# A change to a kernel

A Trainium2 kernel in raw Bass. Each change is traced through the code before it is run; then its result is given, and at the end why.

## The inputs

From the reference program:

~~~python
D_MODEL = 1024
BATCH = 1
SEQ = 256
DEPTH = 2
ATTN_HEADS = 8
ATTN_HEAD_DIM = 64
ATTN_WIDTH = ATTN_HEADS * ATTN_HEAD_DIM
IDX_HEADS = 4
IDX_HEAD_DIM = 64
MAX_TOPK = 256
Q_BLOCK = 128
HGRN_HEADS = 4
HGRN_KEY_DIM = 128
HGRN_VAL_DIM = 128
HGRN_F_WIDTH = HGRN_HEADS * HGRN_KEY_DIM
HGRN_WIDTH = HGRN_HEADS * HGRN_VAL_DIM
HGRN_CHUNK = 64
D_FF = -(-8 * D_MODEL // (3 * 256)) * 256
ROPE_THETA = 10000.0
EPS = 1e-6
IN_WIDTHS = (ATTN_WIDTH, ATTN_WIDTH, ATTN_WIDTH,
             IDX_HEADS * IDX_HEAD_DIM, IDX_HEAD_DIM, IDX_HEADS,
             HGRN_F_WIDTH, HGRN_F_WIDTH, HGRN_WIDTH, HGRN_WIDTH,
             D_MODEL, D_MODEL)
D_IN = sum(IN_WIDTHS)
DEPTH_2 = 1
D_MIX = D_MODEL
ATTN_WIDTH_2 = D_MIX // 2
HEAD_DIM = 64
N_HEADS = ATTN_WIDTH_2 // HEAD_DIM
CONV_WIDTH = D_MIX - ATTN_WIDTH_2
CONV_GROUPS = CONV_WIDTH // HEAD_DIM
CONV_K = 31
D_IN_2 = 3 * ATTN_WIDTH_2 + N_HEADS + 2 * CONV_WIDTH
D_FF_2 = int(math.ceil((8 * D_MODEL / 3) / 256) * 256)
def setup_inputs(seed=0):
    out = dict(first_inputs(seed))
    for name, value in second_inputs(seed + 1).items():
        if name != "x":
            out[name + "_2"] = value
    return out
def setup_inputs(seed=0):
    import zlib
    import numpy as np
    out = dict(_drawn_inputs(seed))
    spreads = {}
    factors = {'norm_mix': 4.07,
     'norm_ffn': 4.4,
     'q_norm': 8.0,
     'k_norm': 8.0,
     'hgrn_norm': 8.0,
     'hgrn_lower_bound': 6.234,
     'conv_b_2': 64.0,
     'conv_ln_g_2': 37.312,
     'conv_ln_b_2': 200.0,
     'mix_pre_g_2': 13.019,
     'mix_post_g_2': 34.224,
     'ffn_pre_g_2': 27.312,
     'ffn_post_g_2': 36.6,
     'ada_b_2': 4.0}
    for name, (base, spread) in spreads.items():
        noise = np.random.default_rng([zlib.crc32(name.encode()), seed]).standard_normal(out[name].shape)
        drawn = base * np.exp(spread * noise) if base else spread * noise
        out[name] = __import__('jax').numpy.asarray(drawn.astype(out[name].dtype))
    for name, factor in factors.items():
        out[name] = (out[name] * factor).astype(out[name].dtype)
    return out
~~~

## The kernel

This version passes the check below. Parts that the changes do not touch are left out, as marked.

~~~python
import math
from contextlib import ExitStack
import numpy as np
import concourse.bass as bass
from concourse import mybir
F32 = mybir.dt.float32
F32R = mybir.dt.float32r
I32 = mybir.dt.int32
U8 = mybir.dt.uint8
ALU = mybir.AluOpType
ACT = mybir.ActivationFunctionType
AX = mybir.AxisListType.X
P = 128
D = 1024
T = 256
NT = T // P
KC = D // P
DH = 64
H = 8
IH = 4
TOPK = 64
RH = 4
CH = 64
# ... lines 24 to 29 stand in the diff
TAKEN = -3e38
LEVELS = (1, 2, 4, 8, 16, 32, 64)
LEVEL_BANK = (2, 3, 1, 2, 3, 0, 1, 2)
RAW = 6
SPL = 3
UC = 256
COLS = {}
for _name, _n in (("norm_mix", 16), ("norm_ffn", 16), ("hgrn_norm", 2), ("lb", 8), ("mix_pre", 8), ("mix_post", 8),
                  ("ffn_pre", 8), ("ffn_post", 8), ("ada_b", 48), ("conv_b", 4), ("ln_g", 4), ("ln_b", 4),
                  ("c", 8), ("conv_w", 4 * CONV_K), ("b_f", 1)):
    COLS[_name] = (sum(n for _, n in COLS.values()), _n)
NPAR = sum(n for _, n in COLS.values())
CCOLS = {"ident": (0, 128), "vis": (128, 256), "inv": (384, 32), "eps": (416, 1)}
NCON = 417
W_AQ, W_AK, W_AV, W_IQ, W_IK, W_HQ, W_HF, W_HI, W_HG, W_GA, W_GB = (
    0, 512, 1024, 1536, 1792, 1860, 2372, 2884, 3396, 3908, 4932)
IKW = DH + IH
V_Q, V_K, V_V, V_F, V_VAL, V_GATE = 0, 512, 1024, 1536, 1544, 2056
PADW = T + CONV_K - 1
# ... lines 49 to 79 left out
UOUT = {b: min(n for n, u in enumerate(UNITS) if u[0] in ("out", "tout") and u[1] == b) for b in range(3)}
# ... lines 81 to 96 left out
NTH_NORM = {1: 0, 3: 1, 4: 2, 5: 3}
# ... lines 98 to 109 left out
    count, bank, last, out, free_at = {"act": 0, "dve": 0, "gu": 0}, 0, {}, [], []
# ... lines 111 to 135 left out
def build(nc, a, out):
    base = (nc.sbuf_base + 31) // 32 * 32
    def at(name, shape, dt, off_kb):
        return nc.alloc_sbuf_tensor_at(name, shape, dt, offset=base + int(off_kb * 1024))[:]
# ... lines 140 to 143 left out
    hh = at("h_hi", [P, KC, T], F32R, 104)
# ... lines 145 to 191 left out
    qsq = at("qk_square", [P, NT, 512], F32, 183)
    rot = at("rope_term", [P, NT, 512], F32, 187)
    rope_w = at("rope_work", [P, 5, NT, 32], F32, 187)
    lbt = at("lb_tmp", [P, 4, RH], F32, 189)
    ada_raw = [at(f"ada_raw{i}", [P, 2048], F32, 144 + 8 * i) for i in range(2)]
    ada_sum = at("ada_sum", [P, 4, UC], F32, 128)
    ada_h = at("ada_sum_hi", [P, 4, UC], F32R, 132)
    ada_l = at("ada_sum_lo", [P, 4, UC], F32R, 136)
    mod_term = at("modulation_term", [P, 4, P], F32, 140)
    posi = at("pos_i", [P, NT], I32, 189.5)
    posf = at("pos_f", [P, NT], F32, 190)
    mskf = at("level_masks_in", [P, len(LEVELS) * P], F32, 191)
    sg = [at(f"silu_g{i}", [P, 512], F32, 183 + 2 * i) for i in range(2)]
    gu = at("gu", [P, 512], F32, 187)
    gu_h = [at(f"gu_hi{i}", [P, 2, T], F32R, 189 + 2 * i) for i in range(2)]
# ... lines 207 to 213 stand in the diff
    lfa = at("f_abs", [8, T], F32, 152)
    lfm = at("f_min", [8, T], F32, 153)
    y2 = at("y2", [P, KC, T], F32, 128)
    ytmp = at("y2_term", [P, 2, T], F32, 136)
    x_tm = xT.rearrange("p (j c) t -> p j (c t)", j=4)
    hn2 = at("h_norm_third", [P, KC, T], F32, 128)
    yg = at("y_gained", [P, 4, 512], F32, 136)
    gain_row = [at("mixer_gain_row", [P, 2, 512], F32, 144), at("ffn_gain_row", [P, 2, 512], F32, 152)]
    xn = at("x_tm_normed", [P, 4, 512], F32, 167)
    gain_diag = at("gain_diagonal", [P, KC, P], F32, 160)
    top = [base + 199 * 1024]
    def small(name, shape, dt=F32):
        t = nc.alloc_sbuf_tensor_at(name, shape, dt, offset=top[0])[:]
        top[0] += (int(np.prod(shape[1:])) * (1 if dt == U8 else 4) + 31) // 32 * 32
        return t
# ... lines 229 to 257 left out
    def pc(name, i=0, n=1):
        o = COLS[name][0] + i
        return par[:, o:o + n]
    S = [nc.alloc_psum_tensor(f"stream{i}", [P, 512], F32)[:] for i in range(4)]
    A = [nc.alloc_psum_tensor(f"steps{i}", [P, 512], F32)[:] for i in range(4)]
    sem = nc.alloc_semaphore
    class Event:
        def __init__(self, name, n=1):
            self.sem, self.n, self.seen = sem(name), n, 0
        def at(self, b, i=0):
            return self.sem, b * self.n + i + 1
        def upto(self, b):
            return self.sem, (b + 1) * self.n
# ... lines 271 to 273 left out
        def step(self):
            self.count += 1
            self.last = (self.sem, self.count)
            return self.sem, 1
        def mark(self, event):
            event.seen += 1
            self.last = (event.sem, event.seen)
            return event.sem, 1
# ... lines 282 to 290 left out
    ones_set, cact_set = Event("ones_set"), Event("cact_set")
    rope_arg, rope_trig, lb_exp, lb_set, lb_max = (Event(n) for n in ("rope_arg", "rope_trig", "lb_exp", "lb_set", "lb_max"))
    n_sq, n_ms, n_rs, n_hn, n_hi, n_lo = (Event(n, k) for n, k in (
        ("norm_squares", 4), ("norm_sum", 1), ("norm_rstd", 1), ("norm_out", 4), ("norm_hi", 4), ("norm_lo", 4)))
    n_fold, p_fold = Event("norm_squares_folded", 4), Event("post_squares_folded", 4)
    p_sq, p_ms, p_rs = Event("post_squares", 4), Event("post_sum"), Event("post_rstd")
    x_hi, x_lo, n_rt, rt_set = Event("x_gained_hi", 4), Event("x_gained_lo", 4), Event("rstd_turned"), Event("rstd_of_token_set")
    sg_silu, d_part = Event("gate_silu_set", 2), Event("down_part", 3)
    x_new = Event("x_updated", 4)
    y_copied = Event("y2_copied", 4)
    x2_new = Event("x2_updated", 4)
    g_diag, g_row, g_set = Event("gain_diagonals_set"), Event("gain_rows", 2), Event("gain_rows_set", 2)
    x_turned, x_set, o_sq2, o_rs2 = Event("x_turned", 4), Event("x_tm_set", 4), Event("out_squares", 4), Event("out_rstd", 2)
    x_scaled, x_sq2, x_ms2 = Event("x_tm_scaled_by_act", 2), Event("x_tm_squares"), Event("x_tm_mean_squares")
    p_part, x_rs, x_norm, h_turned = Event("out_part", 3), Event("x_tm_rstd"), Event("x_tm_normed_set", 2), Event("h_turned", 4)
    ada_hi, ada_lo = sem("ada_hi"), sem("ada_lo")
    ada_read = Event("modulation_read", len(ADA_GROUPS))
    evac["mod"] = ada_read.sem
    gains_set, ones_rounded = Event("gains_set"), Event("ones_rounded")
    sh_hi, sh_lo, v_sig, g_silu = (Event(n) for n in ("shift_hi", "shift_lo", "value_gate_set", "shifted_silu_set"))
    i_rot, i_t, iT_set = Event("index_rotated", 2), Event("index_transposed", 2), Event("index_T_set", 2)
    s_mm, s_relu, s_used, s_sel = (Event(n, k) for n, k in (
        ("score_products", 2), ("score_relu", 2), ("relu_used", 2), ("selected", 2)))
    qk_sq, qk_ss, qk_rs, qk_rot, qk_t, qkT_set = (Event(n, k) for n, k in (
        ("qk_squares", 2), ("qk_sums", 2), ("qk_rstd", 2), ("qk_rotated", 2), ("qk_transposed", 4), ("qkT_set", 4)))
    a_lg, a_mx, a_ex, a_pt, a_pte, a_pv, a_y, a_yt, a_hi, a_lo = (Event(n, k) for n, k in (
        ("logits", 8), ("row_max_set", 2), ("probs_set", 2), ("probs_transposed", 6), ("probsT_set", 6),
        ("attended", 2), ("y_scaled", 2), ("y_transposed", 2), ("ya_hi_set", 2), ("ya_lo_set", 2)))
    r_k, r_m, r_lv, r_o, r_sq, r_var, r_rs, r_y, r_hi, r_lo, r_free, r_copy = (
        Event(n, k) for n, k in (
            ("keys_set", 1), ("decayed", 8),
            ("pair_products", 10), ("recurrence_out", 2), ("o_squares", 2), ("o_sum", 2), ("o_rstd", 2),
            ("yh_set", 1), ("yh_hi_set", 1), ("yh_lo_set", 1), ("pairs_taken", 5), ("blocks_copied", 3)))
    k_long, k_pack = Event("keys_decayed", 6), Event("keys_packed", 7)
    flip_set = Event("reversed_ident_set")
    r_back, r_back_set = Event("values_turned_back"), Event("values_reversed")
    r_diag, m_half = Event("diagonals_taken", 2), Event("merge_half", 2)
    g_sig, g_scaled = Event("gates_set", 2), Event("gates_scaled", 3)
    f_act, q_act, hg_act = Event("forget_set", 2), Event("hgrn_q_set", 2), Event("hgrn_gate_set", 2)
    g_mix, g_hi, g_lo = Event("mixed", 4), Event("mixed_hi", 4), Event("mixed_lo", 4)
# ... lines 331 to 337 stand in the diff
        Event(n, k) for n, k in (
            ("f_parts", 1), ("cum_set", 1), ("conv_folded", 1), ("conv_sum", 1), ("conv_mean", 1),
            ("conv_centred", 1), ("conv_squares", 1), ("conv_var", 1), ("conv_rstd", 1), ("conv_affine", 4),
            ("conv_silu", 4), ("conv_hi_set", 4), ("conv_lo_set", 4)))
    def name_of(m):
        return UNITS[m][2]
    def unit(b, name):
        return next(m for m, u in enumerate(UNITS) if u[1] == b and u[2] == name and u[0] in ("tm", "tw", "fm"))
    def ncols(m):
        return {"down": UC, "merge": UC, "tout": UC}.get(UNITS[m][0], UNITS[m][4])
    def held(m):
        return 2048 if UNITS[m][0] in ("down", "merge", "tout") else (4 if UNITS[m][0] == "tw" else KC) * ncols(m)
    def bank(m, i=0):
        return S[BANKS[m][0][i]]
    def evacuated(m):
        return evac[evac_engine(UNITS[m])], BANKS[m][2]
    HEAD_ORDER = (0, 2, 1, 3, 4, 6, 5, 7)
    conv_bank = bank(UOUT[2] + 3)
    turn_bank = [bank(UOUT[2] + j) for j in range(3)]
    y_bank = [A[1], turn_bank[0]]
    row_bank = [turn_bank[1:3], [turn_bank[2], conv_bank]]
# ... lines 359 to 423 left out
    def _(pe):
# ... lines 425 to 459 left out
        def stream(count, before=None, between=None):
            for _ in range(count):
# ... lines 462 to 476 left out
                h_h, h_l = (xg_h, xg_l) if scaled_after(UNITS[m]) and kind in ("gate", "up") else (xs_h, xs_l) if shifted(UNITS[m]) else (hh, hl)
# ... lines 478 to 483 left out
                if kind == "tm":
                    for t in range(NT):
                        ts = slice(P * t, P * t + P)
                        for k in range(KC):
                            ready(k)
                            dst = bank(m)[:, UC * t:UC * t + w]
                            pe.matmul(dst, hh[:, k, ts], hi[:, k, :], start=k == 0, stop=False)
                            pe.matmul(dst, hl[:, k, ts], hi[:, k, :], start=False, stop=False)
                            mm = pe.matmul(dst, hh[:, k, ts], lo[:, k, :], start=False, stop=k == KC - 1)
# ... lines 493 to 537 left out
        def half_unit(n):
# ... lines 539 to 545 left out
            for k in range(KC):
                ws = (slice(None), k, slice(P * n, P * n + P))
                mm = three(bank(m)[:, T * n:T * n + T], hi[ws], lo[ws], hh[:, k, :], hl[:, k, :], k == 0, k == KC - 1)
# ... lines 549 to 573 left out
        def normed(ni, pairs=range(4)):
            return {2 * j: [n_lo.at(NTH_NORM[ni], j)] for j in pairs}
        def gained(ni, pairs=range(4)):
            return {2 * j: [x_lo.at(ni, j)] for j in pairs}
# ... lines 578 to 584 left out
        def attend(b, qt, free):
# ... lines 586 to 590 left out
            for n, h in enumerate(HEAD_ORDER):
                if (b, qt, n) == (2, 1, 4):
                    yield
# ... lines 594 to 602 left out
            yield
# ... lines 604 to 611 left out
            yield
            if (b, qt) == (2, 1):
# ... lines 614 to 621 left out
                for half in range(2):
                    yield
# ... lines 624 to 631 left out
                yield
                return
            pv = B[2] if qt == 0 else B[0]
            for h in range(H):
                if h % (4 // (qt + 1)) == 0:
                    pe.wait_ge(*a_pte.at(b, (0, 2)[qt] + h // (4 // (qt + 1))))
                for s in range(qt + 1):
                    mm = pe.matmul(pv[:, DH * h:DH * h + DH], prT[:, h, s, :], v[:, s, DH * h:DH * h + DH],
                                   start=s == 0, stop=s == qt)
            mm.then_inc(a_pv.sem, 1)
            yield
            pe.wait_ge(*a_y.at(b, qt))
            dst = B[3] if qt == 0 else B[1]
            for c in range(4):
                mm = pe.transpose(dst[:, P * c:P * c + P], ytm[:, qt, P * c:P * c + P], ident)
            mm.then_inc(a_yt.sem, 1)
            yield
        def last_chunk():
# ... lines 650 to 661 stand in the diff
            pe.wait_ge(*g_diag.at(i))
            if i == 0:
                pe.wait_ge(*x_set.at(0, 2))
            for c in range(KC):
                mm = pe.matmul(row_bank[i][c // 4][:, P * (c % 4):P * (c % 4) + P], ones, gain_diag[:, c, :], start=True, stop=True)
                if c % 4 == 3:
                    mm.then_inc(g_row.sem, 1)
        def turn_x(j):
            for c in range(4):
                mm = pe.transpose(A[j][:, P * c:P * c + P], xT[:, 4 * (j % 2) + c, P * (j // 2):P * (j // 2) + P],
                                  ident)
            mm.then_inc(x_turned.sem, 1)
        def turn_h(half):
            pe.wait_ge(*x_norm.at(0, half))
            pe.wait_ge(*x_scaled.at(0, half))
            for k in range(4 * half, 4 * half + 4):
                for t in range(NT):
                    mm = pe.transpose(A[k // 2][:, T * (k % 2) + P * t:T * (k % 2) + P * t + P],
                                      xn[:, 2 * t + half, P * (k % 4):P * (k % 4) + P], ident)
                if k % 2:
                    mm.then_inc(h_turned.sem, 1)
        def high_parts_first():
            m = cur[0]
            cur[0] += 1
            pe.wait_ge(*lo_at(m))
            for e, c in BANKS[m][1]:
                pe.wait_ge(evac[e], c)
            hi = wh[m % SPL].rearrange("p (k n) -> p k n", k=KC)
# ... lines 690 to 697 stand in the diff
                pe.wait_ge(*n_lo.at(NTH_NORM[5], j))
                for n, k in pairs:
                    out, ws = bank(m)[:, T * n:T * n + T], (slice(None), k, slice(P * n, P * n + P))
                    mm = pe.matmul(out, hi[ws], hl[:, k, :], start=False, stop=k == KC - 1, skip_group_check=True)
            mm.then_inc(unit_done, 1)
        def feed_forward(b):
            if b == 2:
                turn_h(0)
                turn_h(1)
                high_parts_first()
                stream(1)
                pe.wait_ge(*g_set.upto(1))
                stream(3 * FS - 2)
                return
            stream(1, gained(2 * b + 1))
# ... lines 713 to 721 left out
        def first_unit():
# ... lines 723 to 725 left out
            for k in range(4):
                if k % 2 == 0:
                    pe.wait_ge(*x_hi.at(0, k // 2))
                for t in range(NT):
                    pe.matmul(bank(0, t)[:, 0:w], hh[:, k, P * t:P * t + P], hi[:, k, :], start=k == 0, stop=False)
# ... lines 731 to 736 left out
            for k in range(4):
                for t in range(NT):
                    mm = pe.matmul(bank(0, t)[:, 0:w], hh[:, k, P * t:P * t + P], lo[:, k, :], start=False, stop=False)
            mm.then_inc(unit_done, 1)
            cur[0] = 1
        def mixer(b):
# ... lines 743 to 789 left out
            second = attend(b, 1, [a_lo.at(b, 0)])
            next(second)
            stream(1)
            next(second)
            stream(1)
            next(second)
            stream(1)
            next(second)
# ... lines 798 to 863 left out
        stream(6)
        pe.wait_ge(*c_rows.at(0))
        pe.wait_ge(*x_set.upto(0))
        first = attend(2, 0, [evacuated(unit(2, "k1"))])
        second = attend(2, 1, [a_pte.at(2, 1)])
        taps = last_chunk()
        next(first)
        stream(1)
        next(first)
        stream(1)
        next(second)
        pe.wait_ge(*evacuated(unit(2, "v1")))
        next(first)
        next(taps)
        next(first)
# ... lines 879 to 890 stand in the diff
        mm.then_inc(c_var.sem, 1)
        next(second)
        stream(2)
        gain_rows(0)
        stream(2)
        gain_rows(1)
        feed_forward(2)
    @block.scalar
    def _(act):
        lane = Lane("act_lane")
        cur = [0]
        act.dma_start(par, a["params"]).then_inc(gains_in, 16)
        load_x(act, 0)
        load_x(act, 2)
        act.preload_act_table_set("natural_log_exp_and_others")
        def f(out_, in_, func, **kw):
            return act.activation(out_, in_, func, **kw)
        def split(m):
# ... lines 909 to 914 left out
            f(wh[m % SPL][:, 0:n], raw[m % RAW][:, 0:n], ACT.Copy).then_inc(split_hi, 1)
        def step():
            cur[0] += 1
# ... lines 918 to 932 left out
        def rstd(dst, src, n, ev_in, ev_out, load=True):
# ... lines 934 to 936 left out
            f(dst, src, ACT.Ln, scale=1.0 / n, bias=eps[0:dst.shape[0], :]).then_inc(*lane.step())
            act.wait_ge(*lane.last)
            f(dst, dst, ACT.Exp, scale=-0.5).then_inc(*lane.mark(ev_out))
        def shift_hi(i):
            f(xs_h[:, :, T:T + 2], mod[:, 3 * i, :].unsqueeze(2).broadcast_to([P, KC, 2]), ACT.Copy).then_inc(*lane.mark(sh_hi))
        def shifted_in(dst, m, func, event):
            act.wait_ge(*evacuated(m))
            for c in range(2):
                ins = f(dst[:, c, :], dst[:, c, :], func, bias=sbias[:, 0, c:c + 1])
                ins.then_inc(*(lane.mark(event) if c else lane.step()))
        def gained_hi(ni, g, j):
            dst = hh if ni in (0, 2) else xg_h if ni < 4 else xs_h[:, :, 0:T]
            for k in (2 * j, 2 * j + 1):
                ins = f(dst[:, k, :], xT[:, k, :], ACT.Copy, scale=g(k))
# ... lines 951 to 953 left out
        def normed_hi(ni):
            for j in range(4):
                act.wait_ge(*n_hn.at(NTH_NORM[ni], j))
                if ni < 4:
                    f(hh[:, 2 * j:2 * j + 2, :], hn[:, 2 * j:2 * j + 2, :], ACT.Copy).then_inc(*lane.mark(n_hi))
                else:
                    for k in (2 * j, 2 * j + 1):
                        ins = f(hh[:, k, :], hn[:, k, :], ACT.Identity, bias=mod[:, 3 * (ni - 4), k:k + 1])
                        ins.then_inc(*(lane.mark(n_hi) if k % 2 else lane.step()))
        def diagonal_gains(i):
            for c in range(KC):
                ins = f(gain_diag[:, c, :], ident, ACT.Copy, scale=gain[:, 2 + i, c:c + 1])
                ins.then_inc(*(lane.mark(g_diag) if c == KC - 1 else lane.step()))
        def rows_in(i):
            for n in range(2):
                act.wait_ge(*g_row.at(i, n))
                f(gain_row[i][:, n, :], row_bank[i][n], ACT.Copy).then_inc(*lane.mark(g_set))
        def x_turned_in(j):
            act.wait_ge(*x_turned.at(0, j))
            f(x_tm[:, j, :], A[j], ACT.Copy).then_inc(*lane.mark(x_set))
        def row_factor(dst, sums, rest, t, event):
            act.wait_ge(*lane.last)
            f(rest[:, t:t + 1], sums[:, 2 * t:2 * t + 1], ACT.Identity, scale=1.0 / D, bias=eps).then_inc(*lane.step())
            act.wait_ge(*lane.last)
            f(dst[:, t:t + 1], sums[:, 2 * t + 1:2 * t + 2], ACT.Ln, scale=1.0 / D, bias=rest[:, t:t + 1]).then_inc(*lane.step())
            act.wait_ge(*lane.last)
            f(dst[:, t:t + 1], dst[:, t:t + 1], ACT.Exp, scale=-0.5).then_inc(*lane.mark(event))
        def out_squares(j, ready):
            act.wait_ge(*ready)
            f(hn2[:, 2 * j:2 * j + 2, :].rearrange("p c t -> p (c t)"), A[j], ACT.Square, accum_out=den[:, 0, j:j + 1])\
                .then_inc(*lane.mark(o_sq2))
        def out_factor(t):
            row_factor(rs_t, den[:, 0, 0:4], den[:, 1, 0:2], t, o_rs2)
        def x_squares(j):
            act.wait_ge(*x2_new.at(0, j))
            f(hn2[:, 2 * j:2 * j + 2, :].rearrange("p c t -> p (c t)"), x_tm[:, j, :], ACT.Square, accum_out=sum_x[:, j:j + 1])\
                .then_inc(*(lane.mark(x_sq2) if j == 3 else lane.step()))
        def mixer_out():
            out_squares(0, p_part.at(0, 0))
# ... lines 993 to 1002 stand in the diff
            act.wait_ge(*lane.last)
            f(rs_x, rs_x, ACT.Exp, scale=-0.5).then_inc(*lane.mark(x_rs))
            act.wait_ge(*lane.last)
            for j in (2, 3):
                f(xn[:, j, :], x_tm[:, j, :], ACT.Copy, scale=rs_x[:, 1:2]).then_inc(*lane.mark(x_scaled))
            for j in range(4):
                if j == 2:
                    act.wait_ge(*h_turned.at(0, 2))
                    for k in (4, 5):
                        f(hn2[:, k, :], A[2][:, T * (k % 2):T * (k % 2) + T], ACT.Identity, scale=gain[:, 1, k:k + 1],
# ... lines 1013 to 1019 stand in the diff
            act.preload_act_table_set("natural_log_exp_and_others")
            for j in range(4):
                out_squares(j, d_part.at(2, j) if j < 3 else (unit_done, len(UNITS)))
                if j % 2:
                    out_factor(j // 2)
        def attend(b, qt):
            n_s = P * (qt + 1)
            B = A
            act.wait_ge(*a_mx.at(b, qt))
            for h in range(H):
                scale = qsc[:, H * qt + h:H * qt + h + 1] if b < 2 else SCALE
                ins = f(pr[:, h, 0:n_s], pr[:, h, 0:n_s], ACT.Exp, scale=scale, bias=mx[:, qt, h:h + 1],
                        accum_out=den[:, qt, h:h + 1])
                if h == H - 1:
                    ins.then_inc(*lane.mark(a_ex))
                else:
                    ins.then_inc(*lane.step())
            yield
            n_b = 2 * (qt + 1)
            for i in range(n_b):
# ... lines 1040 to 1044 left out
                f(dst, B[i].rearrange("p (n q) -> p n q", n=4), ACT.Copy).then_inc(*lane.mark(a_pte))
            yield
            if (b, qt) == (2, 1):
                for half in range(2):
                    act.wait_ge(*y_yt.at(0, half))
                    f(ya_h[:, 2 * half:2 * half + 2, P:2 * P], y_bank[half][:, 0:256].rearrange("p (c q) -> p c q", c=2), ACT.Copy)\
                        .then_inc(*lane.mark(y_hi))
                yield
# ... lines 1053 to 1055 left out
            f(ya_h[:, :, P * qt:P * qt + P], src, ACT.Copy).then_inc(*lane.mark(a_hi))
            yield
        def feed_forward(b):
            if b < 2:
                f(ones_r, ones, ACT.Copy).then_inc(*lane.mark(ones_rounded))
            for i in range(FS):
# ... lines 1062 to 1078 left out
                f(gu_h[i % 2].rearrange("p c t -> p (c t)"), gu, ACT.Copy).then_inc(f_hi.sem, 1)
                lane.last = f_hi.at(b, i)
                if b < 2 and i - 1 in ADA_STEPS:
                    for j in ADA_GROUPS[ADA_STEPS.index(i - 1)]:
# ... lines 1083 to 1086 left out
                        f(ada_h[:, j % 4, :], ada_sum[:, j % 4, :], ACT.Copy).then_inc(ada_hi, 1)
# ... lines 1088 to 1090 left out
        def wide_evac(dst, c=0):
            for t in range(NT):
                how = dict(scale=rs_t[:, t:t + 1]) if scaled_after(UNITS[here()]) else {}
                ins = f(dst[:, t, :], bank(here(), t)[:, c:c + dst.shape[2]], ACT.Copy, **how)
                ins.then_inc(*(emptied() if t == NT - 1 else lane.step()))
        def mixer(b, x_ready):
            gain_of = lambda k: pc("norm_mix", 8 * b + k)
# ... lines 1098 to 1124 left out
            f(rs_t, A[3][:, 0:2 * P].rearrange("p (t n) -> p n t", t=NT)[:, 0, :], ACT.Copy).then_inc(*lane.mark(rt_set))
            act.wait_ge(*lane.last)
            for t in range(NT):
                f(iq[:, t, :], bank(here(), t)[:, 0:UC], ACT.Copy, scale=rs_t[:, t:t + 1]).then_inc(*lane.step())
            wide_evac(ikw[:, :, 0:IKW], UC)
            split_ahead()
            if b == 0:
                f(cact, pc("c", 0, 8), ACT.Silu).then_inc(*lane.mark(cact_set))
            for j in range(2):
# ... lines 1134 to 1137 left out
                else:
                    for i, (dst, src) in enumerate(((iqT.rearrange("p c t -> p (c t)"), A[1]), (ikT, A[2][:, 0:T]))):
                        act.wait_ge(*i_t.at(b, i))
                        f(dst, src, ACT.Copy).then_inc(*lane.mark(iT_set))
# ... lines 1142 to 1167 left out
            for i in range(2):
                act.wait_ge(*qk_t.at(b, i))
                f(qT[:, 2 * i:2 * i + 2, :].rearrange("p c t -> p (c t)"), A[2 + i], ACT.Copy).then_inc(*lane.mark(qkT_set))
# ... lines 1171 to 1174 left out
            for j in range(2):
                tick()
                for i in range(2 * (1 - j)):
                    act.wait_ge(*qk_t.at(b, 2 + i))
                    f(kT[:, 2 * i:2 * i + 2, :].rearrange("p c t -> p (c t)"), A[i], ACT.Copy)\
                        .then_inc(*lane.mark(qkT_set))
            first, second = attend(b, 0), attend(b, 1)
# ... lines 1182 to 1200 left out
            next(second)
            tick()
            next(second)
            tick()
            def pack(i):
                h = 2 ** i
                for t in range(NT):
                    src, dst = (x.rearrange("p c (n two h) -> p c n two h", two=2, h=h)[:, :, :, t, :] for x in (hk[:, t], kp[i % 2]))
                    ins = f(dst, src, ACT.Copy)
                    ins.then_inc(*(lane.mark(k_pack) if t else lane.step()))
            tick()
            next(second)
# ... lines 1213 to 1218 left out
            def copied(i, rows, t, n):
                h = 2 ** i
                where = 2 * h * n + h
                return f(AT[rows, :, t, where:where + h],
                         level_bank(i)[rows, :, 64 * t + h * n:64 * t + h * n + h], ACT.Copy)
            for i in range(8):
# ... lines 1225 to 1230 left out
                if i % 2:
                    unit_in()
                    f(gates.pop(0), b2(here()), ACT.Copy).then_inc(*emptied())
                if i == 1:
                    act.wait_ge(*r_back.at(b))
                    f(v_back, A[0], ACT.Copy).then_inc(*lane.mark(r_back_set))
                if i < 5:
                    continue
# ... lines 1239 to 1248 left out
                else:
                    f(AT[:, :, 2, :], level_bank(i), ACT.Copy).then_inc(*lane.mark(r_copy))
# ... lines 1251 to 1258 left out
            for i in range(2):
                act.wait_ge(*r_var.at(b, i))
                f(halves[i], A[i], ACT.Ln, scale=1.0 / P, bias=eps).then_inc(*lane.step())
# ... lines 1262 to 1266 left out
            f(gb[:, 6:8, :], b2(here()), ACT.Copy).then_inc(*emptied())
            act.wait_ge(*r_y.at(b))
            f(yh_h, scr, ACT.Copy).then_inc(*lane.mark(r_hi))
# ... lines 1270 to 1272 left out
            for j in range(4):
                tick()
                act.wait_ge(*g_mix.at(b, j))
                f(hh[:, 2 * j:2 * j + 2, :].rearrange("p c t -> p (c t)"), mixa[j % 2], ACT.Copy).then_inc(*lane.mark(g_hi))
            for j in range(4):
                step()
                act.wait_ge(*evacuated(UOUT[b] + j))
                gained_hi(2 * b + 1, lambda k: pc("norm_ffn", 8 * b + k), j)
                if j < 3:
                    split_ahead()
                square(2 * b + 1, j)
            split_ahead()
            feed_forward(b)
        def qk_rstd(b, i):
            rstd(qss[:, i, :], qss[:, i, :], DH, qk_ss.at(b, i), qk_rs, load=b == 0 and i == 0)
        mixer(0, lambda j: (x_in[j], 16))
        mixer(1, lambda j: x_new.at(0, j))
        act.wait_ge(*gains_set.at(0))
        shift_hi(0)
        for j in range(4):
            act.wait_ge(*x_new.at(1, j))
            gained_hi(4, lambda k: gain[:, 0, k:k + 1], j)
            if j:
                square(4, j - 1)
        square(4, 3)
# ... lines 1298 to 1307 stand in the diff
        tick(2)
        act.preload_act_table_set("natural_log_exp_and_others")
        unit_in()
        z = bank(here())[0:8, 0:T]
        bf = pc("b_f")[0:8, :]
        f(lfa, z, ACT.Abs, bias=bf).then_inc(*lane.step())
        act.wait_ge(*lane.last)
        f(lfa, lfa, ACT.Exp, scale=-1.0).then_inc(*lane.step())
        act.wait_ge(*lane.last)
        f(lfa, lfa, ACT.Ln, bias=1.0).then_inc(*lane.mark(c_f))
        tick()
        unit_in()
        act.wait_ge(*v_set.at(0))
        f(sgate, b2(here()), ACT.Sigmoid).then_inc(*emptied())
        tick()
        act.wait_ge(ada_done, 2 * ADA_LAYER)
        f(qa[DH:DH + H], ident[DH:DH + H, DH:DH + H].unsqueeze(2).broadcast_to([H, H, T]), ACT.Copy).then_inc(*lane.step())
        act.wait_ge(*c_cum.at(0))
        f(ka[DH:DH + H], lfa.unsqueeze(1).broadcast_to([H, H, T]), ACT.Copy, scale=-1.0 / SCALE).then_inc(*lane.mark(c_rows))
        act.wait_ge(*n_lo.upto(NTH_NORM[4]))
        for i, dst in enumerate((qa, ka)):
            for j in range(2):
                step()
                unit_in()
                for n in range(2):
                    ins = f(dst[0:DH, 4 * j + n:4 * j + 4:2, :], b2(here())[DH * n:DH * n + DH], ACT.Copy)
                    ins.then_inc(*(emptied() if n else lane.step()))
                split_ahead()
                if not (i and j):
                    diagonals(2 * i + j)
                if i == 0:
                    if j == 0:
                        act.wait_ge(*x_turned.upto(0))
                    x_turned_in(2 * j)
                    x_turned_in(2 * j + 1)
        first, second = attend(2, 0), attend(2, 1)
        next(first)
        for j in range(2):
            step()
            unit_in()
# ... lines 1348 to 1359 stand in the diff
        f(rs, conv_bank[:, T:2 * T], ACT.Copy, scale=1.0 / 512).then_inc(*lane.mark(c_mu))
        act.wait_ge(*c_cen.at(0))
        f(scr, cv, ACT.Square).then_inc(*lane.mark(c_sq))
        next(second)
        rstd(rs, conv_bank[:, 0:T], 512, c_var.at(0), c_rs)
        for c in range(4):
            act.wait_ge(*c_aff.at(0, c))
            f(cv[:, c, :], cv[:, c, :], ACT.Silu, bias=pc("ln_b", c)).then_inc(*lane.mark(c_act))
            act.wait_ge(*lane.last)
            f(yc_h[:, c, :], cv[:, c, :], ACT.Copy).then_inc(*lane.mark(c_hi))
        diagonal_gains(0)
        tick()
        rows_in(0)
        diagonal_gains(1)
        tick()
        act.preload_act_table_set("natural_log_exp_and_others")
# ... lines 1376 to 1381 left out
    def _(dve):
        lane = Lane("dve_lane")
        cur = [0]
        tt, ts_, stt = dve.tensor_tensor, dve.tensor_scalar, dve.scalar_tensor_tensor
# ... lines 1386 to 1395 left out
        def step():
            cur[0] += 1
# ... lines 1398 to 1425 left out
        def gained_lo(ni, g, j):
            hi, lo = (hh, hl) if ni in (0, 2) else (xg_h, xg_l) if ni < 4 else (xs_h[:, :, 0:T], xs_l[:, :, 0:T])
# ... lines 1428 to 1431 left out
        def squares_folded(ni, pairs=range(4)):
            for j in pairs:
# ... lines 1434 to 1438 left out
        def normalise(ni, g, shift=None):
            def low(j):
                dve.wait_ge(*n_hi.at(NTH_NORM[ni], j))
                if shift:
                    for k in (2 * j, 2 * j + 1):
                        ins = stt(hl[:, k, :], hn[:, k, :], shift(k), hh[:, k, :].bitcast(F32), ALU.add, ALU.subtract)
                        ins.then_inc(*(lane.mark(n_lo) if k % 2 else lane.step()))
                    return
                tt(hl[:, 2 * j:2 * j + 2, :], hn[:, 2 * j:2 * j + 2, :], hh[:, 2 * j:2 * j + 2, :].bitcast(F32),
                   ALU.subtract).then_inc(*lane.mark(n_lo))
            dve.wait_ge(*n_rs.at(ni))
            for k in range(KC):
                ins = stt(hn[:, k, :], xT[:, k, :], g(k), rs, ALU.mult, ALU.mult)
                ins.then_inc(*(lane.mark(n_hn) if k % 2 else lane.step()))
# ... lines 1453 to 1463 left out
        def modulation(b, g):
# ... lines 1465 to 1472 left out
            tt(cols, cols, pc("ada_b", first, n), ALU.add).then_inc(*lane.mark(ada_read))
        def gains(b):
            dve.wait_ge(*lane.last)
            if b == 0:
                ts_(gain[:, 0, :], mod[:, 1, :], 1.0, None, ALU.add).then_inc(*lane.step())
                dve.wait_ge(*lane.last)
                tt(gain[:, 0, :], gain[:, 0, :], pc("mix_pre", 0, 8), ALU.mult).then_inc(*lane.mark(gains_set))
                return
            ts_(gain[:, 1, :], mod[:, 4, :], 1.0, None, ALU.add).then_inc(*lane.step())
            tt(gain[:, 2, :], mod[:, 2, :], pc("mix_post", 0, 8), ALU.mult).then_inc(*lane.step())
            tt(gain[:, 3, :], mod[:, 5, :], pc("ffn_post", 0, 8), ALU.mult).then_inc(*lane.step())
            dve.wait_ge(*lane.last)
            tt(gain[:, 1, :], gain[:, 1, :], pc("ffn_pre", 0, 8), ALU.mult).then_inc(*lane.mark(gains_set))
# ... lines 1486 to 1509 left out
        def select(b, qt):
# ... lines 1511 to 1525 left out
            for r in range(TOPK // 8):
# ... lines 1527 to 1531 left out
                if r == 3:
                    yield
# ... lines 1534 to 1537 left out
            yield
        def attend(b, qt, bias):
# ... lines 1540 to 1543 left out
            for n, h in enumerate(HEAD_ORDER):
                if (b, qt, n) == (2, 1, 4):
                    yield
                if n % 2 == 0:
                    dve.wait_ge(*a_lg.at(b, 4 * qt + n // 2))
                dve.tensor_tensor_reduce(pr[:, h, 0:n_s], logit_bank(B, h)[:, 0:n_s], bias,
# ... lines 1550 to 1555 left out
            yield
# ... lines 1557 to 1561 left out
            if (b, qt) == (2, 1):
                for half in range(2):
# ... lines 1564 to 1568 left out
                    yield
# ... lines 1570 to 1573 left out
                yield
# ... lines 1575 to 1578 left out
            yield
# ... lines 1580 to 1583 left out
            yield
# ... lines 1585 to 1587 left out
        def longer_blocks(i):
            first, second = halves(blk[i], 1)
            tt(blk[i + 1].unsqueeze(3), first, second, ALU.mult).then_inc(*lane.step())
# ... lines 1591 to 1620 left out
        def feed_forward(b):
            if b < 2:
                dve.wait_ge(*cact_set.at(0))
            for i in range(FS):
# ... lines 1625 to 1627 left out
                if late:
# ... lines 1629 to 1631 left out
                    if i == 0:
                        normalise(2 * b + 1, lambda k: pc("norm_ffn", 8 * b + k))
# ... lines 1634 to 1663 left out
        def mixer(b):
            if b == 0:
                for j in range(4):
                    gained_lo(0, lambda k: pc("norm_mix", k), j)
# ... lines 1668 to 1706 left out
            first, second = attend(b, 0, sel[:, 0, 0:P]), attend(b, 1, sel[:, 1, :])
# ... lines 1708 to 1737 left out
            next(second)
# ... lines 1739 to 1741 left out
            next(second)
# ... lines 1743 to 1749 left out
            next(second)
# ... lines 1751 to 1771 left out
            for i in range(2):
                dve.wait_ge(*r_rs.at(b, i))
                for c in range(2 * i, 2 * i + 2):
                    stt(scr[:, c, :], A[2 + i][:, T * (c % 2):T * (c % 2) + T], pc("hgrn_norm", b),
# ... lines 1776 to 1792 left out
            for j in range(4):
# ... lines 1794 to 1804 left out
                tt(hl[:, gs, :].rearrange("p c t -> p (c t)"), mixa[j % 2],
                          hh[:, gs, :].rearrange("p c t -> p (c t)").bitcast(F32), ALU.subtract).then_inc(*lane.mark(g_lo))
                if j != 2:
                    split_ahead(range(j // 3, -1, -1))
            for j in range(4):
# ... lines 1810 to 1813 left out
                gained_lo(2 * b + 1, lambda k: pc("norm_ffn", 8 * b + k), j)
# ... lines 1815 to 1821 left out
            next_gain = (lambda k: gain[:, 0, k:k + 1]) if b else (lambda k: pc("norm_mix", 8 + k))
# ... lines 1823 to 1834 left out
        def setup_lb():
            b0, b1 = pc("lb", 0, 4), pc("lb", 4, 4)
# ... lines 1837 to 1888 left out
            ts_(sinT[:, :, 0:32], sinT[:, :, 32:64], -1.0, None, ALU.mult).then_inc(*lane.step())
            dve.wait_ge(*lane.last)
        dve.memset(ones, 1.0).then_inc(*lane.mark(ones_set))
        split(0)
        dve.wait_ge(gains_in, 16)
        mixer(0)
        mixer(1)
        step()
        dve.wait_ge(*n_rs.at(4))
        shifted_evac(sgate, 0, True)
        normalise(4, lambda k: gain[:, 0, k:k + 1], lambda k: mod[:, 0, k:k + 1])
        split_ahead()
        dve.memset(upad[:, :, 0:CONV_K - 1], 0.0).then_inc(*lane.step())
        ts_(vis, vis, -NEG, None, ALU.add).then_inc(*lane.step())
        def conv(taps, chunks):
            for j in taps:
# ... lines 1905 to 1911 stand in the diff
                        ins = stt(cv[:, c, :], src, w, cv[:, c, :], ALU.mult, ALU.add)
                        ins.then_inc(*lane.step())
        step()
        shifted_evac(cv[:, 2:4, :], 1, True)
        dve.wait_ge(*lane.last)
        dve.wait_ge(*v_sig.at(0))
        for c in range(2):
            ins = stt(upad[:, c, CONV_K - 1:PADW], cv[:, 2 + c, :], sbias[:, 1, c:c + 1], sgate[:, c, :], ALU.add, ALU.mult)
            ins.then_inc(*(lane.mark(v_set) if c else lane.step()))
        dve.wait_ge(*lane.last)
        conv(range(0, 1), (0, 1))
        split_ahead()
        conv(range(1, 7), (0, 1))
        tick()
        unit_in()
        m = here()
        dve.wait_ge(*c_f.at(0))
        ts_(lfm, bank(m)[0:8, 0:T], pc("b_f")[0:8, :], 0.0, ALU.add, ALU.min).then_inc(*emptied())
# ... lines 1930 to 1937 left out
        conv(range(7, 10), (0, 1))
        tick()
        conv(range(10, 16), (0, 1))
        tick()
        unit_in()
        dve.wait_ge(*evacuated(here() - 1))
        tt(upad[:, 2:4, CONV_K - 1:PADW], bank(here()).rearrange("p (c t) -> p c t", c=2), sgate, ALU.mult)\
            .then_inc(*emptied())
        conv(range(16, 20), (0, 1))
        tick()
        conv(range(20, 24), (0, 1))
        tick()
        conv(range(24, 28), (0, 1))
        tick()
        first, second = (attend(2, qt, vis[:, T - P * (qt + 1):T]) for qt in range(NT))
        next(first)
        conv(range(28, CONV_K), (0, 1))
        conv(range(0, 18), (2,))
        next(second)
# ... lines 1957 to 1965 stand in the diff
        tt(hn2[:, 0, :], cv[:, 0, :], cv[:, 1, :], ALU.add).then_inc(*lane.step())
# ... lines 1967 to 1973 stand in the diff
        step()
        dve.wait_ge(*c_mu.at(0))
        tt(cv, cv, rs.unsqueeze(1).broadcast_to([P, 4, T]), ALU.subtract).then_inc(*lane.mark(c_cen))
        next(second)
        dve.wait_ge(*c_sq.at(0))
        tt(scr[:, 0:2, :], scr[:, 0:2, :], scr[:, 2:4, :], ALU.add).then_inc(*lane.step())
        dve.wait_ge(*lane.last)
        tt(scr[:, 0, :], scr[:, 0, :], scr[:, 1, :], ALU.add).then_inc(*lane.mark(c_fold2))
        next(second)
        next(second)
        split_ahead()
        dve.wait_ge(*c_rs.at(0))
        for c in range(4):
            stt(cv[:, c, :], cv[:, c, :], pc("ln_g", c), rs, ALU.mult, ALU.mult).then_inc(*lane.mark(c_aff))
        for c in range(4):
            dve.wait_ge(*c_hi.at(0, c))
            tt(yc_l[:, c, :], cv[:, c, :], yc_h[:, c, :].bitcast(F32), ALU.subtract).then_inc(*lane.mark(c_lo))
# ... lines 1991 to 2001 left out
        step()
        dve.wait_ge(*x_set.upto(0))
        parts = [gained_out(0, 0), gained_out(0, 1)]
        for j in range(2):
            finished(0, j, parts[j])
        parts += [gained_out(0, 2), gained_out(0, 3)]
        for j in range(2, 4):
            finished(0, j, parts[j])
        dve.wait_ge(*x_sq2.at(0))
        tt(rest_x, sum_x[:, 0:4:2], sum_x[:, 1:4:2], ALU.add).then_inc(*lane.mark(x_ms2))
        dve.wait_ge(*x_rs.at(0))
        for j in range(2):
            ts_(xn[:, j, :], x_tm[:, j, :], rs_x[:, 0:1], None, ALU.mult).then_inc(*lane.mark(x_norm))
        def affine(j):
            dve.wait_ge(*h_turned.at(0, j))
# ... lines 2017 to 2023 stand in the diff
                .then_inc(*lane.mark(n_lo))
        affine(0)
        affine(1)
        low(0)
        low(1)
        affine(3)
        low(2)
        low(3)
        split_ahead()
        tick()
        feed_forward(2)
        parts = [gained_out(1, j) for j in range(3)]
        finished(1, 0, parts[0])
        parts.append(gained_out(1, 3))
        for j in range(1, 4):
            finished(1, j, parts[j])
    ctx.close()
def _params(i):
    def cols(x):
        return np.ascontiguousarray(x).reshape(-1, P).T
    conv = np.concatenate([np.ascontiguousarray(i["conv_w_2"][0]).T.reshape(4, P, CONV_K)[c] for c in range(4)], axis=1)
# ... lines 2045 to 2049 left out
    return np.ascontiguousarray(np.concatenate(parts + [conv, b_f], axis=1))
# ... lines 2051 to 2089 left out
~~~

## The check

Each version is built for the chip and then run in the instruction-level simulator with its race detector on. The run must end, and the outputs must be finite and agree with the reference within bounds. A version can fail by a data race, a semaphore race, a deadlock, NaN or inf, wrong values, a read of memory that it has not written, or a refusal by the build. The simulator fills memory that was never written with NaN and refuses most reads of bytes that still belong to an earlier tile.

## Change 1, to the kernel above

~~~diff
--- before.py
+++ after.py
@@ -24,6 +24,7 @@
 FF = 2816
 FS = FF // 256
 CONV_K = 31
+CONV_PE = 23
 SCALE = DH ** -0.5
 EPS = 1e-6
 NEG = -1e30
@@ -207,7 +208,7 @@
     gu_l = [at(f"gu_lo{i}", [P, 2, T], F32R, 193 + 2 * i) for i in range(2)]
     upad = at("conv_in", [P, 4, PADW], F32, 183)
     cv = at("conv_acc", [P, 4, T], F32, 188)
-    diag = [at(f"conv_diagonal{j}", [P, P], F32, (194, 155, 148, 124)[j // 8] + 0.5 * (j % 8)) for j in range(CONV_K)]
+    diag = [at(f"conv_diagonal{j}", [P, P], F32, (194, 155, 148)[j // 8] + 0.5 * (j % 8)) for j in range(CONV_PE)]
     yc_h = at("conv_out_hi", [P, 4, T], F32R, 148)
     yc_l = at("conv_out_lo", [P, 4, T], F32R, 155)
     sgate = at("conv_gate", [P, 2, T], F32, 192)
@@ -331,7 +332,8 @@
     y_pv, y_y, y_yt, y_hi, y_lo = (Event("second_" + n, 2) for n in ("attended", "y_scaled", "y_transposed", "ya_hi_set", "ya_lo_set"))
     f_gu, f_hi, f_lo = Event("gu_set", FS), Event("gu_hi_set", FS), Event("gu_lo_set", FS)
     evac["gu"] = f_gu.sem
-    c_diag, c_tap, c_pe = Event("diagonals_set", 4), Event("last_chunk_summed"), Event("last_chunk_set")
+    c_diag, c_tap = Event("diagonals_set", 3), Event("last_chunk_summed")
+    h_first, h_first_hi = Event("third_first_normed"), Event("third_first_hi")
     c_fold2 = Event("conv_squares_folded")
     c_rows, v_set = Event("cum_rows_set"), Event("values_set")
     c_f, c_cum, c_fold, c_ms, c_mu, c_cen, c_sq, c_var, c_rs, c_aff, c_act, c_hi, c_lo = (
@@ -650,12 +652,12 @@
             for e, c in BANKS[UOUT[2] + 3][1]:
                 pe.wait_ge(evac[e], c)
             pe.wait_ge(*evacuated(unit(2, "val1")))
-            for j in range(CONV_K):
+            for j in range(CONV_PE):
+                if j in (4, 8):
+                    yield
                 if j % 8 == 0:
-                    if j:
-                        yield
                     pe.wait_ge(*c_diag.at(0, j // 8))
-                mm = pe.matmul(conv_bank[:, 0:T], diag[j], upad[:, 3, j:j + T], start=j == 0, stop=j == CONV_K - 1)
+                mm = pe.matmul(conv_bank[:, 0:T], diag[j], upad[:, 3, j:j + T], start=j == 0, stop=j == CONV_PE - 1)
             mm.then_inc(c_tap.sem, 1)
             yield
         def gain_rows(i):
@@ -690,8 +692,11 @@
             lo = wl[m % SPL].rearrange("p (k n) -> p k n", k=KC)
             for j in range(4):
                 pairs = [(n, k) for n in range(2) for k in (2 * j, 2 * j + 1)]
-                pe.wait_ge(*n_hi.at(NTH_NORM[5], j))
-                for n, k in pairs:
+                if j:
+                    pe.wait_ge(*n_hi.at(NTH_NORM[5], j))
+                for k, n in ((k, n) for k in (2 * j, 2 * j + 1) for n in range(2)):
+                    if j == 0 and n == 0:
+                        pe.wait_ge(*(n_hi.at(NTH_NORM[5], 0) if k else h_first_hi.at(0)))
                     out, ws = bank(m)[:, T * n:T * n + T], (slice(None), k, slice(P * n, P * n + P))
                     pe.matmul(out, hi[ws], hh[:, k, :], start=k == 0 and n == 0, stop=False, skip_group_check=True)
                     pe.matmul(out, lo[ws], hh[:, k, :], start=False, stop=False, skip_group_check=True)
@@ -879,12 +884,11 @@
         next(taps)
         next(second)
         next(taps)
-        next(taps)
+        next(second)
         next(second)
         pe.wait_ge(*c_fold.at(0))
         mm = pe.matmul(conv_bank[:, T:2 * T], ones, hn2[:, 0, :], start=True, stop=True)
         mm.then_inc(c_ms.sem, 1)
-        next(second)
         next(second)
         pe.wait_ge(*c_fold2.at(0))
         mm = pe.matmul(conv_bank[:, 0:T], ones, scr[:, 0, :], start=True, stop=True)
@@ -993,10 +997,9 @@
             out_squares(1, p_part.at(0, 1))
             out_factor(0)
             out_squares(2, p_part.at(0, 2))
-            x_squares(0)
             out_squares(3, (unit_done, UOUT[2] + 4))
             out_factor(1)
-            for j in range(1, 4):
+            for j in range(4):
                 x_squares(j)
             act.wait_ge(*x_ms2.at(0))
             f(rs_x, rest_x, ACT.Ln, scale=1.0 / D, bias=eps).then_inc(*lane.step())
@@ -1013,7 +1016,13 @@
                           bias=mod[:, 3, k:k + 1]).then_inc(*lane.step())
                     act.wait_ge(*lane.last)
                 else:
+                    if j == 0:
+                        act.wait_ge(*h_first.at(0))
+                        f(hh[:, 0, :], hn2[:, 0, :], ACT.Copy).then_inc(*lane.mark(h_first_hi))
                     act.wait_ge(*n_hn.at(NTH_NORM[5], j if j < 2 else 2))
+                    if j == 0:
+                        f(hh[:, 1, :], hn2[:, 1, :], ACT.Copy).then_inc(*lane.mark(n_hi))
+                        continue
                 f(hh[:, 2 * j:2 * j + 2, :], hn2[:, 2 * j:2 * j + 2, :], ACT.Copy).then_inc(*lane.mark(n_hi))
             rows_in(1)
         def final_out():
@@ -1298,10 +1307,10 @@
         split_ahead()
         rstd(rs, A[0][:, 0:T], D, n_ms.at(4), n_rs)
         def diagonals(n):
-            for j in range(8 * n, min(8 * n + 8, CONV_K)):
+            for j in range(8 * n, min(8 * n + 8, CONV_PE)):
                 o = COLS["conv_w"][0] + CONV_K * 3 + j
                 ins = f(diag[j], ident, ACT.Copy, scale=par[:, o:o + 1])
-                ins.then_inc(*(lane.mark(c_diag) if j in (7, 15, 23, CONV_K - 1) else lane.step()))
+                ins.then_inc(*(lane.mark(c_diag) if j in (7, 15, CONV_PE - 1) else lane.step()))
         tick()
         normed_hi(4)
         shifted_in(sgate, here(), ACT.Sigmoid, v_sig)
@@ -1348,12 +1357,9 @@
             f(v[:, :, UC * j:UC * j + UC], b2(here()), ACT.Copy).then_inc(*emptied())
             if j == 0:
                 next(first)
-                diagonals(3)
             split_ahead()
         next(first)
         next(second)
-        act.wait_ge(*c_tap.at(0))
-        f(cv[:, 3, :], conv_bank[:, 0:T], ACT.Identity, bias=pc("conv_b", 3)).then_inc(*lane.mark(c_pe))
         next(second)
         act.wait_ge(*gains_set.at(1))
         act.wait_ge(*c_ms.at(0))
@@ -1905,7 +1911,7 @@
                 for c in chunks:
                     o = COLS["conv_w"][0] + CONV_K * c + j
                     w, src = par[:, o:o + 1], upad[:, c, j:j + T]
-                    if j == 0:
+                    if j == (0 if c < 3 else CONV_PE):
                         ts_(cv[:, c, :], src, w, pc("conv_b", c), ALU.mult, ALU.add).then_inc(*lane.step())
                     else:
                         dve.wait_ge(lane.sem, lane.count + 1 - len(chunks))
@@ -1957,9 +1963,9 @@
         next(first)
         conv(range(18, 22), (2,))
         next(first)
-        conv(range(22, 26), (2,))
         next(second)
-        conv(range(26, CONV_K), (2,))
+        conv(range(22, CONV_PE), (2,))
+        conv(range(CONV_PE, CONV_K), (2, 3))
         step()
         split_ahead()
         dve.wait_ge(*lane.last)
@@ -1967,7 +1973,9 @@
         dve.wait_ge(*lane.last)
         tt(hn2[:, 0, :], hn2[:, 0, :], cv[:, 2, :], ALU.add).then_inc(*lane.step())
         dve.wait_ge(*lane.last)
-        dve.wait_ge(*c_pe.at(0))
+        dve.wait_ge(*c_tap.at(0))
+        tt(cv[:, 3, :], conv_bank[:, 0:T], cv[:, 3, :], ALU.add).then_inc(*lane.step())
+        dve.wait_ge(*lane.last)
         tt(hn2[:, 0, :], hn2[:, 0, :], cv[:, 3, :], ALU.add).then_inc(*lane.mark(c_fold))
         step()
         split_ahead()
@@ -2017,7 +2025,7 @@
             for k in (2 * j, 2 * j + 1):
                 ins = ts_(hn2[:, k, :], A[j][:, T * (k % 2):T * (k % 2) + T], gain[:, 1, k:k + 1], mod[:, 3, k:k + 1],
                           ALU.mult, ALU.add)
-                ins.then_inc(*(lane.mark(n_hn) if k % 2 else lane.step()))
+                ins.then_inc(*(lane.mark(n_hn) if k % 2 else lane.step() if j else lane.mark(h_first)))
         def low(j):
             dve.wait_ge(*n_hi.at(NTH_NORM[5], j))
             tt(hl[:, 2 * j:2 * j + 2, :], hn2[:, 2 * j:2 * j + 2, :], hh[:, 2 * j:2 * j + 2, :].bitcast(F32), ALU.subtract)\
~~~

### Trace

1. The diff, hunk by hunk.
- Constants: CONV_PE = 23 is added.
- `diag`: 23 tiles of 0.5 KiB at 194, 155 and 148; the group at 124 goes.
- Events: `c_diag` has 3 marks, `c_pe` goes, `h_first` and `h_first_hi` appear.
- PE `last_chunk`: taps 0..22, yields before 4 and 8.
- PE `high_parts_first`: k outer, n inner, split waits for the first pair.
- PE order in the mixer: one `next(taps)` fewer, one `next(second)` moved ahead of the `c_fold` wait.
- ACT `mixer_out`: `x_squares(0)` moves after `out_factor(1)`; for j = 0, hh[0] and hh[1] are copied separately.
- ACT `diagonals`: bound 23, marks at 7, 15, 22; `diagonals(3)` and the `c_pe` evacuation go.
- DVE `conv`: chunk 3 starts at tap 23; calls become (22..22, chunk 2), then (23..30, chunks 2 and 3).
- DVE fold: waits `c_tap` and adds conv_bank[:, 0:T] into cv[:, 3].
- DVE `affine`: k = 0 marks `h_first`.

2. Diagonals. ACT calls `diagonals(2 * i + j)` for 0, 1, 2. The ranges are 0..7, 8..15, 16..22, with marks at 7, 15, 22, so c_diag reaches 3. PE waits at j = 0, 8, 16 for 1, 2, 3. Tile 22 sits at 148 + 3 = 151 KiB, inside the group. Counts agree.

3. PE generator. Trip 1 of `taps` runs j = 0..3, trip 2 runs 4..7, trip 3 runs 8..22 and increments `c_tap`. The mixer has one call early and two in the changed hunk, three in all. `second` is called once early, then four times before c_var's matmul and once after, before and after the change alike, so no StopIteration arises.

4. Can the moved `next(second)` deadlock? Its order is now logits tail, taps 8..22, probability transposes, the segment after them, then `pe.wait_ge(*c_fold.at(0))`. ACT runs Exp and the `a_pte` copies before its `c_ms` wait. DVE takes the second half of the logits before its convolutions and waits `c_tap` afterwards, and PE reaches taps 8..22 with no need of `c_fold`. The PE segment's own body (lines 614 to 621) is left out. The half transposes sit after a further yield and still follow c_ms, which is what DVE's `c_mu` wait needs. No cycle shows in the printed lines.

5. conv_bank. The c_ms matmul has start=True in the bank DVE now reads. DVE does `tt(cv[:, 3, :], conv_bank[:, 0:T], cv[:, 3, :], ALU.add)`, waits `lane.last`, then marks `c_fold`; PE waits `c_fold` before writing. The bits cleared by that start belong to a tap group already stopped. ACT reads the upper half only after c_ms. One PSUM input and one SBUF input is legal on VectorE. The removed ACT wait on `c_tap` also ordered the reuse of 148 and 155 by yc_h and yc_l; ACT's write now follows `c_aff`, which DVE issues after its own `c_tap` wait.

6. DVE `conv`, semaphore arithmetic. The wait is `dve.wait_ge(lane.sem, lane.count + 1 - len(chunks))`, placed only before an `stt`. In a steady run with two chunks, the instruction that last wrote cv[:, c] is two back, so leaving the newest one outstanding is right. With one chunk the value is lane.count, so every earlier step is complete.

7. Now the new boundary: `conv(range(22, CONV_PE), (2,))` followed directly by `conv(range(CONV_PE, CONV_K), (2, 3))`. Let the tap 22 instruction be lane step N. It writes cv[:, 2, :].
- Tap 23, c = 2: j == 0 is false, so the else branch runs. lane.count is N and len(chunks) is 2, so the wait is for N - 1. Then `stt(cv[:, c, :], src, w, cv[:, c, :], ...)` reads and writes cv[:, 2, :].
- Tap 23, c = 3: j == CONV_PE, a `ts_` with no wait, step N + 2.
- Tap 24, c = 2: wait N + 1, the tap 23 writer. Correct.
- Tap 24, c = 3: count N + 3, wait N + 2, the initialiser. Correct.
- Tap 30 is like tap 24.
So exactly one instruction, step N + 1, is not ordered behind step N, whose whole output it reads.

8. Does anything else close it? The body from `for c in chunks:` through the `stt` and its increment is printed in full, and nothing stands between the two calls. The next `dve.wait_ge(*lane.last)` comes only after the whole call. Does the queue close it? The Trainium skill's page "VectorE: DVE Perf Modes" says the DRAIN between Vector instructions does not make a same-engine read-after-write safe, and reports stale tails read without a semaphore. The wait of N - 1 is met as soon as tap 21's step or the intervening work is done. In the version before, every chunk 2 conv call had length 1, so each waited for the full count; the pair (0, 1) never followed a single-chunk call on one of its chunks. This hazard is new.

9. Chunk 3's start: cv[:, 3] was temporary storage for the shifted value, read by the `stt` into upad[:, 1]; DVE waited `lane.last` after that. The upad[:, 3] source was written long before by DVE with `emptied()`, and chunk 2 has been reading its neighbour since. The single-chunk wait at tap 22 is on the lane semaphore, whereas `emptied()` uses an evacuation semaphore; PE waits for that unit, and the later chain through attention covers DVE. No separate failure is drawn from it.

10. Feed-forward entry. `affine(0)` marks h_first at k = 0 and n_hn at k = 1. ACT copies hh[0], marks h_first_hi, waits n_hn, copies hh[1], marks n_hi and continues; n_hi still gets four marks. PE's k = 0 waits h_first_hi, k = 1 waits n_hi(0). DVE `low(0)` waits n_hi(0); the Trainium skill's PSUM page gives ScalarE a strict FIFO queue, and `normed_hi` relies on the same one-mark-per-pair form. In the bank, start is True only at k = 0, n = 0, the first matmul issued; the n = 1 columns have clear bits and overwrite. Sums are unchanged.

11. `x_squares(0)` later: it still writes hn2[:, 0:2] scratch and sum_x[:, 0] on ACT, with x_sq2 marked at j = 3 and x2_new.at(0, 0) waited for. DVE waits x_sq2 only after all of `finished`, so no cycle appears.

12. Weighing. Counts, banks and the new events hold. The missing one-step wait at tap 23 of chunk 2 exists on every run, as an unordered read and write of cv[:, 2, :] on VectorE. It precedes the fold and any output, so the race detector should report it first. The forecast is a data race; the remaining doubt is whether the detector treats adjacent same-engine accesses as ordered, which the kernel's own dense waits argue against.

Verdict before the run: it fails with a data race (chance of passing: 6 in 100).

### Result

The version failed with a data race.

~~~text
RaceCondition: Single-core race (core 0)
READ(conv_acc_138) without proper synchronization with prior op WRITE(conv_acc_138) which is DVE instruction #1201, but this READ is only synchronized with DVE instructions through #1199.
Prior Instruction I-13288 : DVE TensorScalarPtr wait:S[dve_lane]>=624 out=[dt.float32@conv_acc_138_set+512:[[1024, 128], [1, 256]]] in=[dt.float32@conv_in_137_set+594:[[1144, 128], [1, 256]], dt.float32@params_175_set+226:[[267, 128], [1, 1]], dt.float32@conv_acc_138_set+512:[[1024, 128], [1, 256]]] op0=AluOpType.mult reverse0=False op1=AluOpType.add reverse1=False apply_transpose=False is_tensor_scalar_addr=False is_scalar_tensor_tensor=True is_tensor_tensor_scan=False negate_second_output=False  update:S[dve_lane]++1
Current Instruction I-13290 : DVE TensorScalarPtr wait:S[dve_lane]>=624 out=[dt.float32@conv_acc_138_set+512:[[1024, 128], [1, 256]]] in=[dt.float32@conv_in_137_set+595:[[1144, 128], [1, 256]], dt.float32@params_175_set+227:[[267, 128], [1, 1]], dt.float32@conv_acc_138_set+512:[[1024, 128], [1, 256]]] op0=AluOpType.mult reverse0=False op1=AluOpType.add reverse1=False apply_transpose=False is_tensor_scalar_addr=False is_scalar_tensor_tensor=True is_tensor_tensor_scan=False negate_second_output=False  update:S[dve_lane]++1
~~~

## Trying a fix

Step 7 found this fault. The WRITE, I-13288 (#1201), is tap 22 of chunk 2, lane step 625; the READ, I-13290, is tap 23, whose wait is 625 + 1 - 2 = 624. A full-count wait must stand between the two `conv` calls; no other printed call pair narrows this way.

~~~diff
--- before.py
+++ after.py
@@ -1966,4 +1966,5 @@
         next(second)
         conv(range(22, CONV_PE), (2,))
+        dve.wait_ge(*lane.last)
         conv(range(CONV_PE, CONV_K), (2, 3))
         step()
~~~

The added wait holds DVE until step 625 has finished, so tap 23 reads a complete cv[:, 2, :]; from tap 24 the two-chunk arithmetic is exact. It waits only for an instruction already issued on DVE, so it adds no deadlock and changes no count. The remaining risk is a fault that this race hid, in the moved `next(second)` over left-out lines, the `c_tap` fold or the split `h_first` hand-over; those look sound as printed. Chance of passing: 84 in 100.

The patched version passed the check.

The patch cures the fault: the patched version passed, so tap 23 of chunk 2 was the one missing order the check found; it was not run on a chip. Every part of the change stays. A wait between the two calls is not the only mend: by the same count, walking the two chunks as `(3, 2)` would also mend it, since chunk 3's start would then stand between the two steps. That form was not run. The hunks on the other engines were checked only together.

## Why change 1 failed

The code's rule is that waiting for all but the newest step is enough only if the newest step did not write the chunk that is read. It comes from `dve.wait_ge(lane.sem, lane.count + 1 - len(chunks))`, which counts the chunks of the present call and knows nothing of the call before. Until the change, chunk 2 was summed only in one-chunk calls, whose wait covers every earlier step.

On a chip, the Trainium skill's page "VectorE: DVE Perf Modes" says the DRAIN does not make a same-engine read-after-write safe. It measured stale scalars and stale tails. Tap 23 reads the 256 columns from the first on, not the tail alone, so stale data here on a chip is possible but not shown by this run.

The trace in hindsight. The forecast was right. Step 7 decided it: "the wait is for N - 1". Its statement that tap 24 waits for N + 1 on chunk 2 and N + 2 on chunk 3 also recounts correctly, and the patched version rests on it.

Step 4 left lines 614 to 621 unseen, step 9 assumed a "later chain through attention", and step 11 relied on the left-out body of `finished`. The patched version passed the simulator check, so that check found no deadlock and no further fault in those places. The failing run also settles step 12's doubt: the detector does not take adjacent accesses on VectorE as ordered.

To carry over. Where a loop's semaphore wait is computed from how many independent accumulators it interleaves, recount the wait for the first trip after a call with a different number, set or order of accumulators, since the newest step may then be the writer of the very accumulator read.
